# A change to a kernel

A Trainium2 kernel in raw Bass. Each change is traced through the code before it is run; then its result is given, and at the end why.

## The inputs

From the reference program:

~~~python
D_MODEL = 1024
BATCH = 1
SEQ = 256
DEPTH = 1
CHUNK = 64
N_MEM = 256
EPS = 1e-6
SB_HEADS = 8
SB_HEAD_DIM = 64
SB_WIDTH = SB_HEADS * SB_HEAD_DIM
SB_Q_BLOCK = 128
GDN_HEADS = 4
GDN_HEAD_DIM = 128
GDN_WIDTH = GDN_HEADS * GDN_HEAD_DIM
CONV_WIDTH = 4
X_HEADS = 4
X_HEAD_DIM = D_MODEL // X_HEADS
PEER_HEADS = 8
PEER_KEYS = 128
PEER_EXPERTS = PEER_KEYS * PEER_KEYS
PEER_TOPK = 16
PEER_QDIM = 256
PEER_TOKEN_BLOCK = 128
IN_SPLIT_SIZES = (SB_WIDTH, SB_WIDTH, SB_WIDTH, GDN_WIDTH, GDN_WIDTH, GDN_WIDTH, GDN_WIDTH,
                  GDN_HEADS, GDN_HEADS, D_MODEL, D_MODEL)
IN_COLS = 3 * SB_WIDTH + 4 * GDN_WIDTH + 2 * GDN_HEADS + 2 * D_MODEL
GLA_HEADS = 4
GLA_DK = 128
GLA_DV = 128
GLA_LOWRANK = 16
GLA_TAU = 16.0
GLA_QK = GLA_HEADS * GLA_DK
GLA_V = GLA_HEADS * GLA_DV
SGU_GROUPS = 4
SGU_GROUP_DIM = 128
SGU_BLOCK = 128
SGU_W = SGU_GROUPS * SGU_GROUP_DIM
PEER_DKEY = 256
PEER_NKEYS = 128
PEER_EXPERTS_2 = PEER_NKEYS * PEER_NKEYS
def setup_inputs(seed=0):
    out = dict(first_inputs(seed))
    for name, value in second_inputs(seed + 1).items():
        if name != "x":
            out[name + "_2"] = value
    return out
def setup_inputs(seed=0):
    import zlib
    import numpy as np
    out = dict(_drawn_inputs(seed))
    spreads = {}
    factors = {'g_cross': 3.327,
     'g_mem': 2.79,
     'gla_norm_g_2': 67.424,
     'sgu_ln_g_2': 154.462,
     'sgu_ln_b_2': 156.218,
     'sgu_b_2': 74.261,
     'g_peer': 3.065,
     'norm2_g_2': 21.175}
    for name, (base, spread) in spreads.items():
        noise = np.random.default_rng([zlib.crc32(name.encode()), seed]).standard_normal(out[name].shape)
        drawn = base * np.exp(spread * noise) if base else spread * noise
        out[name] = __import__('jax').numpy.asarray(drawn.astype(out[name].dtype))
    for name, factor in factors.items():
        out[name] = (out[name] * factor).astype(out[name].dtype)
    return out
~~~

## The kernel

This version passes the check below. Parts that the changes do not touch are left out, as marked.

~~~python
import numpy as np
import concourse.bass as bass
from concourse import mybir
from contextlib import ExitStack
F32 = mybir.dt.float32
F32R = mybir.dt.float32r
U32 = mybir.dt.uint32
ALU = mybir.AluOpType
ACT = mybir.ActivationFunctionType
AX = mybir.AxisListType
D = 1024
WR = 4
# ... lines 13 to 37 left out
V_IOTA = 97
V_END = 113
# ... lines 40 to 53 left out
    return np.ascontiguousarray(np.concatenate(mats, axis=1))
# ... lines 55 to 58 left out
    def up(self, *step):
        self.count += self.by
        self.values[step] = self.count
        return self.handle, self.by
    def at(self, *step):
        return self.handle, self.values.get(step, 1) if Signal.counting else self.values[step]
# ... lines 65 to 72 left out
    def take(self, use, *freed):
        n = self.n
        self.n += 1
        self.turn[use] = n
        self.freed.append(freed)
        old = self.freed[n - len(self.places)] if n >= len(self.places) else ()
        return self.place(use), [s.at(*step) for s, *step in old]
    def index(self, use):
        return (self.turn.get(use, 0) if Signal.counting else self.turn[use]) % len(self.places)
    def place(self, use):
        return self.places[self.index(use)]
def in_turn(*strands):
    heads = []
    for n, s in enumerate(strands):
        beat = next(s, None)
        if beat is not None:
            heads.append([beat, n, s])
    while heads:
        first = min(heads, key=lambda x: (x[0], x[1]))
        beat = next(first[2], None)
        if beat is None:
            heads.remove(first)
        else:
            first[0] = max(beat, first[0])
class Quiet:
    def wait_ge(self, *a):
        return self
    def then_inc(self, *a):
        return self
    def matmul(self, *a, **k):
        return self
    transpose = activation = tensor_tensor = tensor_scalar = scalar_tensor_tensor = matmul
    tensor_reduce = tensor_tensor_reduce = tensor_copy = reciprocal = memset = matmul
    max = max_index = match_replace = dma_start = indirect_dma_start = matmul
def P1(n):
    return 20 + 6.8 * n
def gdn_beat(t, x):
    if t == 0:
# ... lines 111 to 118 stand in the diff
T_LOW = {1: (768, 1.08), 2: (1681, 1.08)}
def build(nc, a):
    with ExitStack() as ctx:
        sb = lambda name, shape, dt=F32: ctx.enter_context(nc.sbuf_tensor(name, shape, dt))
# ... lines 123 to 127 left out
        VH, VL = sb("v_hi", [128, 2, VD], F32R), sb("v_lo", [128, 2, VD], F32R)
        GH, GL = sb("g_hi", [128, 2, 256], F32R), sb("g_lo", [128, 2, 256], F32R)
        AB0 = sb("ab_sb", [128, 1024])
        BIG = sb("big_sb", [128, 32768])
        AB = [AB0[:, :], BIG[:, 7168:8192]]
        WSH, WSL = sb("wsm_hi", [128, 128], F32R), sb("wsm_lo", [128, 128], F32R)
        CST = sb("cst_sb", [128, C_END * 128])
        VEC = sb("vec_sb", [128, V_END])
        X = sb("x_sb", [128, 2, D])
        NT = sb("nt_sb", [128, 4096])
        N = NT[:, 0:2048].rearrange("p (t d) -> p t d", t=2)
        TA, TB = NT[:, 2048:3072], NT[:, 3072:4096]
        SW = sb("sw_sb", [128, 2080])
        R = BIG[:, 16384:27648]
        JUNK = sb("junk_sb", [128, D], mybir.dt.bfloat16)
# ... lines 143 to 155 stand in the diff
        vec = lambda i, n=1: VEC[:, i:i + n]
        r4 = lambda ap: ap.rearrange("p (a b) -> p a b", a=4)
        c2 = lambda ap: ap.rearrange("p (c t) -> p c t", c=2)
        k8 = lambda ap: ap.rearrange("p (k t) -> p k t", k=8)
        hs = lambda ap, h: ap[:, h * 128:(h + 1) * 128]
# ... lines 161 to 171 left out
        WSM = SUB[:, 0, 0:64]
# ... lines 173 to 175 left out
        beta, y8, ay, sp8, gg, ea = [small(n, s) for n, s in ((8, "beta"), (8, "y"), (8, "ay"), (8, "sp"), (8, "gg"), (4, "ea"))]
# ... lines 177 to 182 left out
        ta3, tb3 = k8(TA), k8(TB)
# ... lines 184 to 230 left out
        vec_in, ident_in, wsm_in, cst_in, row_in, subk2_in, sguw_in, gup_in, wlr_in, sgub_in = loads = [landing(n) for n in (
            "vec_in ident_in wsm_in cst_in row_in subk2_in sguw_in gup_in wlr_in sgub_in").split()]
        x_in, mem_in, w_in, kept_in, sub_in, u_in, v_in, low_in, out_in = slots = [
            [landing(f"{n}{i}") for i in range(k)] for n, k in (
                ("x_in", 2), ("mem_in", 2), ("w_in", WR), ("kept_in", 2), ("sub_in", 2), ("u_in", UR), ("v_in", 5), ("low_in", 7), ("out", 2))]
        ring_a, ring_b, ring_c, ring_m = Ring(banks[2:4]), Ring(banks[4:6]), Ring(banks[6:8]), Ring(banks[0:2])
# ... lines 237 to 252 left out
        def sync_program(e):
# ... lines 254 to 259 left out
            def first():
                yield 0
                for t in range(2):
                    e.dma_start(X[:, t, :], a["x"][t * 128:(t + 1) * 128, :]).then_inc(*x_in[t].up("x"))
                e.dma_start(VEC[:], a["vec"]).then_inc(*vec_in.up("all"))
                e.dma_start(CST[:, 0:128], a["cst"][:, 0:128]).then_inc(*ident_in.up("all"))
                e.dma_start(WSM, a["wsm"]).then_inc(*wsm_in.up("all"))
                yield 5
                e.dma_start(CST[:, 128:], a["cst"][:, 128:]).then_inc(*cst_in.up("all"))
                for t in range(2):
                    e.dma_start(MN[:, t, :], a["mem"][t * 128:(t + 1) * 128, :]).then_inc(*mem_in[t].up("mem"))
# ... lines 271 to 274 left out
                def up(t, half_, beats):
                    for n in range(2):
                        yield beats[n]
                        chunk(("up", 1, t, half_, n), UP[1, half_] + n, (mix_p, "up", 1, t, half_, n))
# ... lines 279 to 335 left out
            def rows():
# ... lines 337 to 345 left out
                e.dma_start(SWT, a["sguw"]).then_inc(*sguw_in.up("all"))
                e.dma_start(GUP, a["gup"]).then_inc(*gup_in.up("all"))
                e.dma_start(WLR, a["wlr"]).then_inc(*wlr_in.up("all"))
                e.dma_start(SGB, a["sgub"]).then_inc(*sgub_in.up("all"))
                yield 1077
                e.wait_ge(*low_v.at("sum", 1, 1))
                e.dma_start(SUB[:, 0, :], a["subk2"]).then_inc(*subk2_in.up("all"))
# ... lines 353 to 355 left out
                yield 1570
                e.wait_ge(*norm_v.at("n3", "peer", 2, 1, 1))
                e.dma_start(ROW[0:1, :], a["rows"][R_FINAL2:R_FINAL2 + 1, :]).then_inc(*row_in.up("final", 2))
# ... lines 359 to 371 stand in the diff
                for s, (c, ts) in enumerate(STEPS):
                    b = s - 3 if s < EARLY else s - 5
                    yield T_EARLY[l][0] - 100 + s if s < 3 else T_EARLY[l][0] + T_EARLY[l][1] * (s - 2) if s < EARLY \
                        else T_VAL[l][0] - 3 + s * 0.1 if s < EARLY + 5 else T_VAL[l][0] + T_VAL[l][1] * (s - EARLY - 4)
                    if s < 2:
                        e.wait_ge(*mix_p.at("co" if l == 1 else "sq", l, 1, 3))
                        e.wait_ge(*sel_p.at("q", l, 1, 7))
                    elif s == 2:
                        e.wait_ge(*dot_a.at("act", l, 0, 7))
                    elif s < EARLY:
                        e.wait_ge(*val_p.at("early", l, s - 3))
                    elif s < EARLY + 3:
                        e.wait_ge(*val_p.at("early", l, (15, 13, 14)[s - EARLY]))
                    elif s < EARLY + 5:
# ... lines 386 to 390 left out
            def store():
                for t in range(2):
                    yield (1966, 1991)[t]
                    for h in range(2):
                        e.wait_ge(*norm_v.at("fin", 2, t, h))
                        e.dma_start(a["out"][t * 128:(t + 1) * 128, h * 512:(h + 1) * 512],
                                    X[:, t, h * 512:(h + 1) * 512]).then_inc(*out_in[t].up(h))
# ... lines 398 to 400 left out
        def tensor_program(e):
            def take(ring, use, *done):
                bank, free = ring.take(use, *done)
                for f in free:
                    e.wait_ge(*f)
                return bank
# ... lines 407 to 444 left out
            def norm_x():
                yield 8
                e.wait_ge(*ident_in.at("all"))
# ... lines 448 to 584 left out
            def stick(t):
                ring = ring_b if t else ring_c
                for grp in range(2):
                    pb = 64 * grp
# ... lines 589 to 622 left out
            def up(l, t, half_, src, beats, ready):
                for n in range(2):
                    use = ("up", l, t, half_, n)
                    w, landed = weight(use)
                    for c in range(4):
                        yield beats[n] + 0.85 * c
                        if c == 0:
                            bk = take(ring_a, use, (mix_v, "up", l, t, half_, n))
                            if n == 0:
                                for r in ready:
                                    e.wait_ge(*r)
                            e.wait_ge(*landed)
                        for k in range(4):
                            i = e.matmul(hs(bk, c), w[:, k * 512 + c * 128:k * 512 + (c + 1) * 128], src[:, k * 128:(k + 1) * 128],
                                         start=k == 0, stop=k == 3)
                    i.then_inc(*mix_p.up(*use))
# ... lines 639 to 715 left out
            def peer_norm(l, t):
                b = {(1, 0): 292, (1, 1): 508, (2, 0): 1234, (2, 1): 1446}[l, t]
                yield from transposed(ring_a, ("peer", l), t, N[:, t, :], (b, b + 1), "n3", norm_a)
# ... lines 719 to 727 stand in the diff
                        w = SP[:, kept(h), :]
                        if t == 0:
                            e.wait_ge(*kept_in[kept(h)].at(l))
                    else:
                        w, landed = weight(use)
# ... lines 733 to 759 stand in the diff
            def gates(l, t):
                T, dt = T_GATE[l, t]
                ab = gate_places(t)
                yield T
                bk = take(ring_c, ("at", l, t), (gate_a, "at", l, t))
                e.wait_ge(*dot_v.at("mu", l, t, 7))
                e.transpose(bk[:, 0:128], H[:, t, :], ident).then_inc(*gate_p.up("at", l, t))
                for j in range(32):
                    yield T + dt * j + 2
                    place = ab[j % len(ab)]
# ... lines 770 to 776 left out
            def values(l):
                for s, (c, ts) in enumerate(STEPS):
# ... lines 779 to 904 left out
        def scalar_program(e):
            def act(out, in_, func, scale=1.0, bias=0.0, **kw):
                return e.activation(out, in_, func, bias=bias, scale=scale, **kw)
            def copy(out, in_, scale=1.0):
                return act(out, in_, ACT.Copy, scale)
# ... lines 910 to 1103 left out
            def stick(t):
                ring = ring_b if t else ring_c
                for grp in range(2):
                    pb = 64 * grp
                    for kb in range(t, -1, -1):
# ... lines 1109 to 1124 left out
                        act(s, s, ACT.Exp, -1.0).then_inc(*stick_a.up("exp", t, grp, kb))
                        yield b + 1.4
                        e.wait_ge(*stick_a.at("exp", t, grp, kb))
                        act(s, s, ACT.Ln, bias=1.0).then_inc(*stick_a.up("ln", t, grp, kb))
                    for kb in range(t, -1, -1):
                        yield 100 + 14 * grp if t == 0 else 207.2 + 46 * grp + 0.8 * (1 - kb)
                        e.wait_ge(*stick_v.at("a", t, grp, kb))
                        act(ZC[t][kb], ZC[t][kb], ACT.Exp).then_inc(*stick_a.up("a", t, grp, kb))
                    yield 104.2 + 14.3 * grp if t == 0 else 234 + 34 * grp
                    e.wait_ge(*stick_p.at("out", t, grp))
                    copy(OSB[t][pb:pb + 64, :], ring.place(("stick", t, "out", grp))[pb:pb + 64, :]).then_inc(*stick_a.up("out", t, grp))
            def row(what, l, place, beat):
                yield beat
                for h in range(2):
                    e.wait_ge(*row_p.at(what, l, h))
                    copy(half(place, h), ring_c.place(("row", what, l, h))[:, :]).then_inc(*row_a.up(what, l, h))
            def mixer1(t):
# ... lines 1142 to 1155 left out
                for h in range(4):
# ... lines 1157 to 1161 left out
                    act(PP[:, h, :], ring_a.place(("score", t, n))[:, j * 256:(j + 1) * 256], ACT.Exp, 1.0 / 16, small(4, "mx", t)[:, h:h + 1],
                        accum_out=small(4, "sum", t)[:, h:h + 1]).then_inc(*cross_a.up("exp", t, h))
# ... lines 1164 to 1171 left out
            def peer_norm(l, t):
                b = {(1, 0): 282, (1, 1): 499, (2, 0): 1225, (2, 1): 1433}[l, t]
                yield from squares(("peer", l, t), X[:, t, :], (b, b + 6.8), x_added(mix_v, *(("co", 1) if l == 1 else ("sq", 2)), t))
                for h in range(2):
                    yield b + 10.8 + 0.8 * h
                    e.wait_ge(*norm_p.at("peer", l, t, h))
# ... lines 1178 to 1195 stand in the diff
                    yield T + dt * k + 3
                    g = UB[(128 * t + k) % UR]
                    if pooled(k):
                        e.wait_ge(*dot_g.at("dot", l, t, k))
                        act(g, g, ACT.Copy, accum_out=H[:, t, k:k + 1]).then_inc(*dot_a.up("dot", l, t, k))
# ... lines 1201 to 1205 left out
            def gates(l, t):
                T, dt = T_GATE[l, t]
                ab = gate_places(t)
                if t:
                    yield T - 1
# ... lines 1211 to 1213 left out
                copy(EF[:, t, :, :], c2(ring_c.place(("et", l, t))[:, 0:256])).then_inc(*gate_a.up("et", l, t))
                yield T + 0.5
                e.wait_ge(*gate_p.at("at", l, t))
                copy(GATE[:, t, :], ring_c.place(("at", l, t))[:, 0:128]).then_inc(*gate_a.up("at", l, t))
                e.wait_ge(*gate_a.now())
                gm = GM[:, 1 - t, :, :].rearrange("p c t -> p t c")
                def place_out(j):
                    if j == 0:
                        if t:
                            e.wait_ge(*dot_v.at("dot", l, 1, 127))
                            e.wait_ge(*sel_p.at("q", l, 1, 7))
# ... lines 1225 to 1241 left out
            def values(l):
                for s, (c, ts) in enumerate(STEPS):
# ... lines 1244 to 1250 left out
                    elif s == EARLY:
                        e.wait_ge(*sel_p.at("q", l, 1, 7))
# ... lines 1253 to 1341 left out
        def vector_program(e):
            def tt(out, x, y, op):
                return e.tensor_tensor(out, x, y, op)
            def ts(out, x, s1, op0, s2=None, op1=None):
                return e.tensor_scalar(out, x, s1, s2, op0, op1) if op1 is not None else e.tensor_scalar(out, x, s1, None, op0)
            def stt(out, x, s, y, op0, op1):
                return e.scalar_tensor_tensor(out, x, s, y, op0, op1)
# ... lines 1349 to 1451 left out
            def gdn(t):
# ... lines 1453 to 1548 left out
                stt(OG[t], bank("on")[:, :], vec(V_GDN), GZ[t], ALU.mult, ALU.mult).then_inc(*gdn_v.up(t, "og"))
            def stick(t):
                ring = ring_b if t else ring_c
                for grp in range(2):
                    for kb in range(t, -1, -1):
                        s, z = SPB[t][kb], ZC[t][kb]
                        if kb == t:
                            yield 90.8 + 15.5 * grp if t == 0 else 187 + 48 * grp
                            e.wait_ge(*stick_p.at("s", t, grp, kb))
                            if t == 0 and grp == 0:
                                e.wait_ge(*conv_a.at(5, 1))
                                e.wait_ge(*cst_in.at("all"))
                            if grp:
                                e.wait_ge(*stick_p.at("out", t, grp - 1))
                            tt(r4(z), r4(ring.place(("stick", t, "s", grp, kb))[:, :]), cm4(C_NEG), ALU.add).then_inc(*stick_v.up("z", t, grp, kb))
                        yield 94.8 + 15.5 * grp if t == 0 else (195 + 6.5 * (1 - kb) if grp == 0 else 238.8 + 3.6 * (1 - kb))
                        e.wait_ge(*stick_a.at("ln", t, grp, kb))
                        stt(s, z, 0.0, s, ALU.max, ALU.add).then_inc(*stick_v.up("sp", t, grp, kb))
                    for kb in range(t, -1, -1):
                        yield 99.3 + 14.5 * grp if t == 0 else 206.5 + 46 * grp + 0.7 * (1 - kb)
                        e.wait_ge(*stick_p.at("tri", t, grp, kb))
                        tt(ZC[t][kb], ring.place(("stick", t, "tri", grp, kb))[:, :], ZC[t][kb], ALU.add).then_inc(*stick_v.up("a", t, grp, kb))
            def up(l, t, half_, gates_, beats):
                for n in range(2):
                    yield beats[n]
                    use = ("up", l, t, half_, n)
                    gslice = half(gates_, n)
                    bk = ring_a.place(use)
                    e.wait_ge(*mix_p.at(*use))
                    if half_ == 0:
                        if n == 0:
                            e.wait_ge(*(mix_a.at("sg", t) if l == 1 else proj_a.at("ev", ("in2", 15))))
                        tt(half(TA, n), bk[:, :], gslice, ALU.mult).then_inc(*mix_v.up("up", l, t, 0, n))
                    else:
                        tt(gslice, bk[:, :], gslice, ALU.mult).then_inc(*mix_v.up("up", l, t, 1, n))
                        e.wait_ge(*mix_v.now())
                        tt(half(TA, n), half(TA, n), gslice, ALU.add).then_inc(*mix_v.up("mg", l, t, n))
            def square(key, t, beats):
                for n in range(2):
                    yield beats[n]
                    e.wait_ge(*mix_p.at(*key, t, 2 * n + 1))
                    tt(half(X[:, t, :], n), half(X[:, t, :], n), ring_a.place((*key, t, "out", n))[:, :], ALU.add).then_inc(*mix_v.up(*key, t, n))
            def mixer1(t):
# ... lines 1592 to 1598 left out
                mx, sm, rc = small(4, "mx", t), small(4, "sum", t), small(4, "rc", t)
                for n in range(2):
# ... lines 1601 to 1603 left out
                    e.tensor_reduce(m, ring_a.place(("score", t, n))[:, :].rearrange("p (a b) -> p a b", a=2), axis=AX.X, op=ALU.max).then_inc(
                        *cross_v.up("max", t, n))
                    e.wait_ge(*cross_v.now())
                    ts(m, m, -1.0 / 16, ALU.mult).then_inc(*cross_v.up("mx", t, n))
                    yield 255.7 + s + 2.4 * n
                    e.wait_ge(*cross_a.at("exp", t, 2 * n + 1))
                    e.reciprocal(rc[:, 2 * n:2 * n + 2], sm[:, 2 * n:2 * n + 2]).then_inc(*cross_v.up("rc", t, n))
                    e.wait_ge(*cross_v.now())
                    for h in (2 * n, 2 * n + 1):
                        ts(PP[:, h, :], PP[:, h, :], rc[:, h:h + 1], ALU.mult).then_inc(*cross_v.up("pn", t, h))
# ... lines 1614 to 1619 left out
            def weighted(what, l, t, dst, beats):
                for h in range(2):
# ... lines 1622 to 1625 left out
                    stt(half(dst, h), half(X[:, t, :], h), small(1, "r", what, l, t), half(ROW, h), ALU.mult, ALU.mult).then_inc(
# ... lines 1627 to 1631 left out
            def final(l, t):
                b = {(1, 0): 1041, (1, 1): 1076, (2, 0): 1962, (2, 1): 1988}[l, t]
                yield from mean(("fin", l, t), (b, b + 0.8))
# ... lines 1635 to 1723 stand in the diff
                    slot = (128 * t + k) % UR
                    g = UB[slot]
                    yield T + dt * k
                    if not pooled(k):
                        e.wait_ge(*u_in[slot].at(l, t, k))
                        e.tensor_tensor_reduce(g, g, N[:, t, :], 1.0, 0.0, ALU.mult, ALU.add, H[:, t, k:k + 1]).then_inc(*dot_v.up("dot", l, t, k))
                    if k % 16 == 15:
                        yield T + dt * k + 4
                        hb = H[:, t, k - 15:k + 1]
                        e.wait_ge(*dot_a.at("act", l, t, k // 16))
                        tt(hb, hb, GATE[:, t, k - 15:k + 1], ALU.mult).then_inc(*dot_v.up("mu", l, t, k // 16))
            def gates(l, t):
                T, dt = T_GATE[l, t]
                ab = gate_places(t)
                io = cm(C_IOTA)
                for j in range(32):
                    yield {1: 460, 2: 1382}[l] + 2 * j if t == 0 and j < 2 else T + dt * j
                    place = ab[j % len(ab)]
# ... lines 1742 to 1748 left out
                    else:
                        e.wait_ge(*gate_p.at("mm", l, t, j - len(ab)))
                    tt(place.rearrange("p (w j c) -> p w j c", w=2, j=4), io.unsqueeze(1).unsqueeze(1).broadcast_to([128, 2, 4, 128]),
                       EF[:, t, :, 4 * j:4 * j + 4].unsqueeze(3).broadcast_to([128, 2, 4, 128]), ALU.is_equal).then_inc(*gate_v.up("eq", l, t, j))
                    if t:
                        yield T + dt * j + 0.5
# ... lines 1755 to 1757 left out
                        for n in range(4):
                            if n not in ONACT[t]:
                                i = ts(hs(place, n), hs(place, n), GATE[:, t, 4 * j + n:4 * j + n + 1], ALU.mult)
                        i.then_inc(*gate_v.up("sc", l, t, j))
            def lows(l):
                T, dt = T_LOW[l]
                for n in range(256):
                    t, k = n // 128, n % 128
                    yield (T - 100 + 6 * n if n < 3 else T + dt * n) + 6
                    g = LSL[n % 7]
# ... lines 1768 to 1774 stand in the diff
                    if k == 1:
                        ts(dst, g, h, ALU.mult).then_inc(*low_v.up(l, t, k))
                    else:
                        stt(dst, g, h, dst, ALU.mult, ALU.add).then_inc(*low_v.up(l, t, k))
                    if k == 127:
                        e.wait_ge(*low_v.now())
                        tt(X[:, t, 0:FD], X[:, t, 0:FD], SUB[:, t, :], ALU.add).then_inc(*low_v.up("sum", l, t))
            def values(l):
                for s, (c, ts_) in enumerate(STEPS):
# ... lines 1784 to 1796 left out
                    for t in range(2):
                        if s == (127, 143)[t]:
                            for m, (n0, n1) in enumerate(MM):
# ... lines 1800 to 1802 left out
                                tt(xs, xs, sums[t][m][:, 0:n1 - n0], ALU.add).then_inc(*fin_v.up("fin", l, t, m))
            def norm_2():
# ... lines 1805 to 1808 left out
                e.wait_ge(*sguw_in.at("all"))
# ... lines 1810 to 1816 left out
            def gla(t):
# ... lines 1818 to 1823 left out
                stt(s1, s1, 0.0, s0, ALU.min, ALU.subtract).then_inc(*gla_v.up(t, "la"))
# ... lines 1825 to 1848 left out
                ts(f, ss, 1.0 / 128, ALU.mult, EPS, ALU.add).then_inc(*gla_v.up(t, "f"))
                yield at(1142)
                e.wait_ge(*gla_g.at(t))
                for h in range(4):
                    i = ts(hs(s3, h), hs(s3, h), hcol(f, h), ALU.mult)
# ... lines 1854 to 1857 left out
                tt(r4(RT[t]), r4(RT[t]), vec(V_GLA, 4).unsqueeze(2).broadcast_to([128, 4, 128]), ALU.mult).then_inc(*gla_v.up(t, "rg"))
# ... lines 1859 to 1861 left out
                if t:
                    e.wait_ge(*sel_p.at("q", 2, 0, 7))
                tt(TB[:, 0:512], bank("on")[:, :], RT[t], ALU.mult).then_inc(*gla_v.up(t, "ya"))
            def sgu(t):
                b = 1112 + 265.5 * t
                XC = SW[:, 0:512]
                sm, ss, m, r = [small(1, s, t) for s in ("ssm", "sss", "sm", "sr")]
                yield b
# ... lines 1870 to 1876 stand in the diff
                e.wait_ge(*sgu_v.now())
                ts(XC, SV2[t], sm, ALU.add).then_inc(*sgu_v.up(t, "xc"))
                yield b + 5
                e.wait_ge(*sgu_a.at(t))
                ts(m, ss, 1.0 / 512, ALU.mult, EPS, ALU.add).then_inc(*sgu_v.up(t, "m"))
# ... lines 1882 to 1885 left out
                stt(XC, XC, r, LNR[:, 0:512], ALU.mult, ALU.mult).then_inc(*sgu_v.up(t, "xr"))
                e.wait_ge(*sgu_v.now())
                tt(XC, XC, LNR[:, 512:1024], ALU.add).then_inc(*sgu_v.up(t, "vn"))
# ... lines 1889 to 1892 left out
                else:
                    e.wait_ge(*sel_p.at("q", 2, 0, 7))
                tt(TB[:, 512:1024], ring_c.place(("sgu", t))[:, :], SUT[t], ALU.mult).then_inc(*sgu_v.up(t, "yb"))
# ... lines 1896 to 1900 left out
        def gpsimd_program(e):
# ... lines 1902 to 1907 left out
            def norms():
                yield 5.5
                e.wait_ge(*vec_in.at("all"))
# ... lines 1911 to 1940 left out
            def gather(out, table, t, k):
                return e.indirect_dma_start(out, None, table, bass.IndirectOffsetOnAxis(ap=IDX[:, t, k:k + 1], axis=0))
            def rows(l, t):
                T, dt = T_GATHER[l, t]
# ... lines 1945 to 1952 stand in the diff
                        pt, pk = (n - UR) // 128, (n - UR) % 128
                        e.wait_ge(*(dot_a if pooled(pk) else dot_v).at("dot", l, pt, pk))
                    gather(UB[n % UR], a[f"u{l}"], t, k).then_inc(*u_in[n % UR].up(l, t, k))
            def dots(l, t):
                T, dt = T_DOT[l, t]
                for k in range(POOLDOT - 1, 128, POOLDOT):
                    slot = (128 * t + k) % UR
                    yield T + dt * k - 1
# ... lines 1961 to 1964 left out
            def lows(l):
                T, dt = T_LOW[l]
                for n in range(256):
                    t, k = n // 128, n % 128
                    yield T - 100 + 6 * n if n < 3 else T + dt * n
                    if n == 0:
                        e.wait_ge(*mix_p.at("co" if l == 1 else "sq", l, 1, 3))
                        e.wait_ge(*sel_p.at("q", l, 1, 7))
# ... lines 1973 to 1980 left out
            def gla(t):
                yield 1141.4 + 256 * t
                e.wait_ge(*gla_v.at(t, "f"))
                root(small(4, "gf", t), small(4, "gf", t), 4).then_inc(*gla_g.up(t))
            def sgu(t):
                yield 1117.5 + 265.5 * t
                e.wait_ge(*sgu_v.at(t, "m"))
                root(small(1, "sr", t), small(1, "sm", t), 1).then_inc(*sgu_g.up(t))
# ... lines 1989 to 2016 left out
def lay_out(i):
# ... lines 2018 to 2029 left out
    w2 = f("w_in_2")[0]
# ... lines 2031 to 2036 left out
    vec = np.zeros((128, V_END), np.float32)
# ... lines 2038 to 2077 left out
~~~

## The check

Each version is built for the chip and then run in the instruction-level simulator with its race detector on. The run must end, and the outputs must be finite and agree with the reference within bounds. A version can fail by a data race, a semaphore race, a deadlock, NaN or inf, wrong values, a read of memory that it has not written, or a refusal by the build. The simulator fills memory that was never written with NaN and refuses most reads of bytes that still belong to an earlier tile.

## Change 1, to the kernel above

~~~diff
--- before.py
+++ after.py
@@ -111,8 +111,8 @@
         return x
     return x + 222 if x < 89 else 311 + (x - 89.3) * 1.66 if x < 138 else x + 254
 T_SEL = {(1, 0): 298, (1, 1): 513, (2, 0): 1239, (2, 1): 1452}
-T_GATHER = {(1, 0): (311, 2.0), (1, 1): (567, 1.48), (2, 0): (1249, 1.78), (2, 1): (1476, 1.5)}
-T_DOT = {(1, 0): (316, 2.0), (1, 1): (575, 1.48), (2, 0): (1255, 1.78), (2, 1): (1482, 1.5)}
+T_GATHER = {(1, 0): (328, 1.9), (1, 1): (567, 1.48), (2, 0): (1268, 1.65), (2, 1): (1482, 1.46)}
+T_DOT = {(1, 0): (335, 1.9), (1, 1): (575, 1.48), (2, 0): (1275, 1.65), (2, 1): (1489, 1.46)}
 T_GATE = {(1, 0): (632, 3.75), (1, 1): (767, 1.62), (2, 0): (1573, 3.5), (2, 1): (1688, 1.65)}
 T_EARLY = {1: (755, 3.0), 2: (1688, 2.5)}
 T_VAL = {1: (823, 1.93), 2: (1745, 1.87)}
@@ -143,13 +143,12 @@
         ROW = sb("row_sb", [128, D])
         SUB = sb("sub_sb", [128, 2, 256])
         SM = sb("sm_sb", [128, 420])
-        SV = sb("sv_sb", [128, 2, 130])
-        SU = sb("su_sb", [128, 2, 96], U32)
+        SV = sb("sv_sb", [128, 2, 230])
+        SU = sb("su_sb", [128, 160], U32)
         IDX = sb("idx_sb", [128, 2, 128], U32)
         GATE = sb("gate_sb", [128, 2, 128])
         H = sb("h_sb", [128, 2, 128])
         EF = sb("ef_sb", [128, 2, 2, 128])
-        BVS = [sb("bv0_sb", [128, 17]), sb("bv1_sb", [128, 17])]
         banks = [ctx.enter_context(nc.psum_tensor(f"bank{i}", [128, 512], F32)) for i in range(8)]
         cm = lambda i: CST[:, i * 128:(i + 1) * 128]
         cm4 = lambda i: cm(i).unsqueeze(1).broadcast_to([128, 4, 128])
@@ -359,13 +358,13 @@
             def subkeys():
                 for n in range(16):
                     t, h = n // 8, n % 8
-                    yield 120 if n < 2 else T_SEL[1, t] + 16 * (h - 2) + 3 if h > 1 else 420 + 10 * h
+                    yield 120 if n < 2 else T_SEL[1, t] + 34 * (h // 2 - 1) + 4 if h > 1 else 420 + 10 * h
                     if n == 0:
                         e.wait_ge(*split_v.at("wsm", 1))
                     elif n == 1:
                         e.wait_ge(*proj_p.at("gbt"))
                     else:
-                        e.wait_ge(*sel_p.at("s", 1, (n - 2) // 8, (n - 2) % 8))
+                        e.wait_ge(*sel_p.at("s", 1, (n - 2) // 8, (n - 2) % 8 // 2))
                     e.dma_start(SUB[:, n % 2, :], a["subk1"][h]).then_inc(*sub_in[n % 2].up(t, h))
             def values(l):
                 table = a[f"vh{l}"]
@@ -719,9 +718,11 @@
             def queries(l, t):
                 T = T_SEL[l, t]
                 for h in range(8):
-                    yield T - 4 + (0, 6, 13)[h] if h < 3 else T + 16 * h - 20
+                    j = h // 2
+                    yield (T - 4 if j == 0 else T + 34 * j - 24) + 4 * (h % 2)
                     use = ("q", l, t, h)
-                    bk = take(ring_c, use, (sel_a, "qt", l, t, h))
+                    if h % 2 == 0:
+                        bk = take(ring_c, ("q", l, t, j), (sel_a, "qt", l, t, j))
                     if h == 0:
                         e.wait_ge(*norm_a.at("tab", "peer", l, t, 1))
                     if h in KEEP:
@@ -733,27 +734,27 @@
                         e.wait_ge(*landed)
                     for c in range(2):
                         for k in range(8):
-                            i = e.matmul(hs(bk, c), w[:, k * 256 + c * 128:k * 256 + (c + 1) * 128], tb3[:, k, :], start=k == 0, stop=k == 7)
+                            i = e.matmul(hs(bk, 2 * (h % 2) + c), w[:, k * 256 + c * 128:k * 256 + (c + 1) * 128], tb3[:, k, :], start=k == 0, stop=k == 7)
                     i.then_inc(*sel_p.up(*use))
             def scores(l, t):
                 T = T_SEL[l, t]
-                for h in range(8):
-                    yield T + (1, 12)[h] if h < 2 else T + 16 * h - 3
-                    QT = SW[:, h % 2 * 256:h % 2 * 256 + 256]
-                    sp = h % 2 if l == 1 else 0
-                    bk = take(ring_c, ("s", l, t, h), (sel_v, "x1", l, t, h))
-                    e.wait_ge(*sel_a.at("qt", l, t, h))
-                    if l == 1:
-                        e.wait_ge(*sub_in[sp].at(t, h))
-                    elif t == 0 and h == 0:
-                        e.wait_ge(*subk2_in.at("all"))
-                    for c in range(2):
-                        i = e.matmul(hs(bk, c), hs(QT, c), SUB[:, sp, c * 128:(c + 1) * 128], start=True, stop=True)
-                    i.then_inc(*sel_p.up("s", l, t, h))
+                for j in range(4):
+                    yield T + 5 if j == 0 else T + 34 * j - 4
+                    bk = take(ring_c, ("s", l, t, j), (sel_v, "x1", l, t, j))
+                    e.wait_ge(*sel_a.at("qt", l, t, j))
+                    for h in (2 * j, 2 * j + 1):
+                        sp = h % 2 if l == 1 else 0
+                        if l == 1:
+                            e.wait_ge(*sub_in[sp].at(t, h))
+                        elif t == 0 and h == 0:
+                            e.wait_ge(*subk2_in.at("all"))
+                        for c in range(2):
+                            i = e.matmul(hs(bk, 2 * c + h % 2), hs(SW, 2 * (h % 2) + c), SUB[:, sp, c * 128:(c + 1) * 128], start=True, stop=True)
+                    i.then_inc(*sel_p.up("s", l, t, j))
             def experts(l, t):
                 yield {(1, 0): 459, (1, 1): 753, (2, 0): 1374, (2, 1): 1686}[l, t]
                 bk = take(ring_c, ("et", l, t), (gate_a, "et", l, t))
-                e.wait_ge(*sel_v.at("ix", l, t, 7))
+                e.wait_ge(*sel_v.at("ix", l, t, 3))
                 for w in range(2):
                     i = e.transpose(hs(bk, w), EF[:, t, w, :], ident)
                 i.then_inc(*gate_p.up("et", l, t))
@@ -1178,18 +1179,21 @@
                     copy(tb3[:, 4 * h:4 * h + 4, :], r4(ring_a.place(("peer", l, t, h))[:, :])).then_inc(*norm_a.up("tab", "peer", l, t, h))
             def queries(l, t):
                 T = T_SEL[l, t]
-                for h in range(8):
-                    yield T + (0.5, 11.8)[h] if h < 2 else T + 16 * h - 3.5
-                    e.wait_ge(*sel_p.at("q", l, t, h))
-                    copy(SW[:, h % 2 * 256:h % 2 * 256 + 256], ring_c.place(("q", l, t, h))[:, 0:256]).then_inc(*sel_a.up("qt", l, t, h))
+                for j in range(4):
+                    yield T + 4 if j == 0 else T + 34 * j - 5
+                    e.wait_ge(*sel_p.at("q", l, t, 2 * j + 1))
+                    if j:
+                        e.wait_ge(*sel_p.at("s", l, t, j - 1))
+                    copy(SW[:, 0:512], ring_c.place(("q", l, t, j))[:, :]).then_inc(*sel_a.up("qt", l, t, j))
             def softmax(l, t):
                 T = T_SEL[l, t]
-                for h in range(8):
-                    yield T + 17 * h + 11
-                    F = SV[:, h % 2, :]
-                    e.wait_ge(*sel_v.at("nb", l, t, h))
-                    act(GATE[:, t, h * 16:(h + 1) * 16], BVS[h % 2][:, 0:16], ACT.Exp, bias=F[:, 128:129], accum_out=F[:, 129:130]).then_inc(
-                        *sel_a.up("ge", l, t, h))
+                for j in range(4):
+                    yield T + 34 * j + 23
+                    F = SV[:, j % 2, :]
+                    e.wait_ge(*sel_v.at("nb", l, t, j))
+                    for h in range(2):
+                        act(GATE[:, t, j * 32 + h * 16:j * 32 + (h + 1) * 16], F[:, 192 + 16 * h:208 + 16 * h], ACT.Exp,
+                            bias=F[:, 224 + h:225 + h], accum_out=F[:, 226 + h:227 + h]).then_inc(*sel_a.up("ge", l, t, j, h))
             def experts(l, t):
                 T, dt = T_DOT[l, t]
                 for k in range(128):
@@ -1635,89 +1639,101 @@
                 yield from weighted("fin", l, t, X[:, t, :], (b + 2.4, b + 3))
             def select(l, t):
                 T = T_SEL[l, t]
-                S2 = SW[:, 768:1024]
-                CD, CD2 = SW[:, 1024:1280], SW[:, 1280:1536]
-                OH = SW[:, 1536:2048].rearrange("p (w a b) -> p w a b", w=2, a=16)
-                for h in range(8):
-                    step = 0.5
-                    b = T + 17 * h + 2
-                    F, U, BV = SV[:, h % 2, :], SU[:, h % 2, :], BVS[h % 2]
-                    w2 = lambda ap: ap.rearrange("p (w a) -> p w a", w=2)
-                    vv, iif, abf = w2(F[:, 0:32]), w2(F[:, 32:64]), w2(F[:, 64:96])
-                    ii, ab, pos = w2(U[:, 0:32]), w2(U[:, 32:64]), U[:, 64:80]
-                    ef = EF[:, t, :, h * 16:(h + 1) * 16]
-                    SS = ring_c.place(("s", l, t, h))
-                    at = lambda *s: sel_v.at(*s, l, t, h)
-                    up_ = lambda *s: sel_v.up(*s, l, t, h)
-                    for c in range(2):
-                        yield b + step * c
-                        if c == 0:
-                            e.wait_ge(*sel_p.at("s", l, t, h))
-                        e.max(vv[:, c, 0:8], hs(SS, c)).then_inc(*up_("m1", c))
-                    for c in range(2):
-                        yield b + step * (2 + c)
-                        e.wait_ge(*at("m1", c))
-                        e.match_replace(hs(S2, c), vv[:, c, 0:8], hs(SS, c), -3e38).then_inc(*up_("mr", c))
-                    for c in range(2):
-                        yield b + step * (4 + c)
-                        i = e.max_index(ii[:, c, 0:8], vv[:, c, 0:8], hs(SS, c))
-                    i.then_inc(*sel_v.up("x1", l, t, h))
-                    for c in range(2):
-                        yield b + step * (6 + c)
-                        e.wait_ge(*at("mr", c))
-                        e.max(vv[:, c, 8:16], hs(S2, c)).then_inc(*up_("m2", c))
-                    for c in range(2):
-                        yield b + step * (8 + c)
-                        e.wait_ge(*at("m2", c))
-                        e.max_index(ii[:, c, 8:16], vv[:, c, 8:16], hs(S2, c)).then_inc(*up_("x2", c))
-                    yield b + step * 10
-                    tt(CD.rearrange("p (a b) -> p a b", a=16), vv[:, 0, :].unsqueeze(2).broadcast_to([128, 16, 16]),
-                       vv[:, 1, :].unsqueeze(1).broadcast_to([128, 16, 16]), ALU.add).then_inc(*up_("cd"))
-                    yield b + step * 11
-                    e.wait_ge(*at("x2", 1))
+                S2 = SW[:, 512:1024]
+                CD, CD2 = [SW[:, 1024 + 272 * i:1296 + 272 * i].rearrange("p (h c) -> p h c", h=2) for i in range(2)]
+                OH = SW[:, 1568:2080].bitcast(mybir.dt.bfloat16).rearrange("p (v k a) -> p v k a", v=4, a=16)
+                ii, pos, row_, low3 = SU[:, 0:64], SU[:, 64:96], SU[:, 96:128], SU[:, 128:160]
+                for j in range(4):
+                    beat = lambda n: T + 34 * j + 6.5 + 0.5 * n
+                    F = SV[:, j % 2, :]
+                    vv, iif, abf = F[:, 0:64], F[:, 64:128], F[:, 128:192]
+                    v4 = vv.rearrange("p (c h a) -> p c h a", c=2, h=2)
+                    BV, nb, sm, rc, e8 = F[:, 192:224], F[:, 224:226], F[:, 226:228], F[:, 228:230], abf[:, 32:64]
+                    first, rest = [lambda x, v, o=o: x[:, 16 * v + o:16 * v + o + 8] for o in (0, 8)]
+                    ef = EF[:, t, :, j * 32:(j + 1) * 32]
+                    SS = ring_c.place(("s", l, t, j))
+                    at = lambda *s: sel_v.at(*s, l, t, j)
+                    up_ = lambda *s: sel_v.up(*s, l, t, j)
+                    for v in range(4):
+                        yield beat(v)
+                        if v == 0:
+                            e.wait_ge(*sel_p.at("s", l, t, j))
+                        e.max(first(vv, v), hs(SS, v)).then_inc(*up_("m1", v))
+                    for v in range(4):
+                        yield beat(4 + v)
+                        e.wait_ge(*at("m1", v))
+                        e.match_replace(hs(S2, v), first(vv, v), hs(SS, v), -3e38).then_inc(*up_("mr", v))
+                    for v in range(4):
+                        yield beat(8 + v)
+                        i = e.max_index(first(ii, v), first(vv, v), hs(SS, v))
+                    i.then_inc(*sel_v.up("x1", l, t, j))
+                    for v in range(4):
+                        yield beat(12 + v)
+                        e.wait_ge(*at("mr", v))
+                        e.max(rest(vv, v), hs(S2, v)).then_inc(*up_("m2", v))
+                    yield beat(16)
+                    e.wait_ge(*at("m2", 3))
+                    tt(CD[:, :, 16:136].rearrange("p h (a b) -> p h a b", b=8), v4[:, 0, :, 1:16].unsqueeze(3).broadcast_to([128, 2, 15, 8]),
+                       v4[:, 1, :, 0:8].unsqueeze(2).broadcast_to([128, 2, 15, 8]), ALU.add).then_inc(*up_("cd"))
+                    yield beat(17)
+                    tt(CD[:, :, 0:16], v4[:, 0, :, 0:1].broadcast_to([128, 2, 16]), v4[:, 1, :, :], ALU.add).then_inc(*up_("cd0"))
+                    for v in range(4):
+                        yield beat(18 + v)
+                        e.max_index(rest(ii, v), rest(vv, v), hs(S2, v)).then_inc(*up_("x2", v))
+                    for h in range(2):
+                        yield beat(22 + h)
+                        e.wait_ge(*at("cd0"))
+                        e.max(first(BV, h), CD[:, h, :]).then_inc(*up_("b1", h))
+                    yield beat(24)
+                    e.wait_ge(*at("x2", 3))
                     e.tensor_copy(iif, ii).then_inc(*up_("fi"))
-                    yield b + step * 12
-                    e.wait_ge(*at("cd"))
-                    e.max(BV[:, 0:8], CD).then_inc(*up_("b1"))
-                    yield b + step * 13
-                    e.wait_ge(*at("b1"))
-                    e.match_replace(CD2, BV[:, 0:8], CD, -3e38).then_inc(*up_("br"))
-                    yield b + step * 14
-                    e.max_index(pos[:, 0:8], BV[:, 0:8], CD).then_inc(*up_("y1"))
-                    yield b + step * 15
-                    e.wait_ge(*at("br"))
-                    e.max(BV[:, 8:16], CD2).then_inc(*up_("b2"))
-                    yield b + step * 15.5
-                    e.wait_ge(*at("b2"))
-                    ts(F[:, 128:129], BV[:, 0:1], -1.0, ALU.mult).then_inc(*sel_v.up("nb", l, t, h))
-                    yield b + step * 16
-                    e.max_index(pos[:, 8:16], BV[:, 8:16], CD2).then_inc(*up_("y2"))
-                    yield b + step * 17
-                    e.wait_ge(*at("y2"))
-                    ts(ab[:, 0, :], pos, 4, ALU.logical_shift_right).then_inc(*up_("pa"))
-                    ts(ab[:, 1, :], pos, 15, ALU.bitwise_and).then_inc(*up_("pb"))
-                    yield b + step * 18
+                    for h in range(2):
+                        yield beat(25 + h)
+                        e.wait_ge(*at("b1", h))
+                        e.match_replace(CD2[:, h, :], first(BV, h), CD[:, h, :], -3e38).then_inc(*up_("br", h))
+                    for h in range(2):
+                        yield beat(27 + h)
+                        e.max_index(first(pos, h), first(BV, h), CD[:, h, :]).then_inc(*up_("y1", h))
+                    for h in range(2):
+                        yield beat(29 + h)
+                        e.wait_ge(*at("br", h))
+                        e.max(rest(BV, h), CD2[:, h, :]).then_inc(*up_("b2", h))
+                    yield beat(31)
+                    e.wait_ge(*at("b2", 1))
+                    ts(nb, BV.rearrange("p (h k) -> p h k", h=2)[:, :, 0], -1.0, ALU.mult).then_inc(*sel_v.up("nb", l, t, j))
+                    for h in range(2):
+                        yield beat(32 + h)
+                        e.max_index(rest(pos, h), rest(BV, h), CD2[:, h, :]).then_inc(*up_("y2", h))
+                    yield beat(34)
+                    e.wait_ge(*at("y2", 1))
+                    ts(row_, pos, 3, ALU.logical_shift_right).then_inc(*up_("pr"))
+                    ts(low3, pos, 7, ALU.bitwise_and).then_inc(*up_("pl"))
+                    yield beat(35)
+                    e.wait_ge(*at("pr"))
+                    ts(e8, row_, 1.0, ALU.is_equal, 8.0, ALU.mult).then_inc(*up_("e8"))
+                    ts(abf[:, 0:32], row_, -1.0, ALU.add, 0.0, ALU.max).then_inc(*up_("pa"))
+                    yield beat(36)
+                    e.wait_ge(*at("e8"))
+                    tt(abf[:, 32:64], low3, e8, ALU.add).then_inc(*up_("pb"))
+                    yield beat(37)
                     e.wait_ge(*at("pb"))
-                    e.tensor_copy(abf, ab).then_inc(*up_("pf"))
-                    yield b + step * 19
-                    e.wait_ge(*at("pf"))
-                    tt(OH, abf.unsqueeze(3).broadcast_to([128, 2, 16, 16]),
-                       vec(V_IOTA, 16).unsqueeze(1).unsqueeze(1).broadcast_to([128, 2, 16, 16]), ALU.is_equal).then_inc(*up_("oh"))
-                    yield b + step * 20
+                    tt(OH, abf.rearrange("p (v k) -> p v k", v=4).unsqueeze(3).broadcast_to([128, 4, 16, 16]),
+                       vec(V_IOTA, 16).unsqueeze(1).unsqueeze(1).broadcast_to([128, 4, 16, 16]), ALU.is_equal).then_inc(*up_("oh"))
+                    yield beat(39)
                     e.wait_ge(*at("oh"))
-                    tt(OH, OH, iif.unsqueeze(2).broadcast_to([128, 2, 16, 16]), ALU.mult).then_inc(*up_("om"))
-                    yield b + step * 21
+                    tt(OH, OH, iif.rearrange("p (v a) -> p v a", v=4).unsqueeze(2).broadcast_to([128, 4, 16, 16]), ALU.mult).then_inc(*up_("om"))
+                    yield beat(41)
                     e.wait_ge(*at("om"))
-                    e.tensor_reduce(ef, OH, axis=AX.X, op=ALU.add).then_inc(*up_("er"))
-                    yield b + step * 22
+                    e.tensor_reduce(ef, OH.rearrange("p (w h) k a -> p w (h k) a", w=2), axis=AX.X, op=ALU.add).then_inc(*up_("er"))
+                    yield beat(43)
                     e.wait_ge(*at("er"))
-                    stt(IDX[:, t, h * 16:(h + 1) * 16], ef[:, 0, :], 128.0, ef[:, 1, :], ALU.mult, ALU.add).then_inc(*sel_v.up("ix", l, t, h))
-                    yield b + step * 25
-                    gt = GATE[:, t, h * 16:(h + 1) * 16]
-                    e.wait_ge(*sel_a.at("ge", l, t, h))
-                    e.reciprocal(BV[:, 16:17], F[:, 129:130]).then_inc(*up_("rc"))
+                    stt(IDX[:, t, j * 32:(j + 1) * 32], ef[:, 0, :], 128.0, ef[:, 1, :], ALU.mult, ALU.add).then_inc(*sel_v.up("ix", l, t, j))
+                    yield beat(45)
+                    gt = GATE[:, t, j * 32:(j + 1) * 32].rearrange("p (h k) -> p h k", h=2)
+                    e.wait_ge(*sel_a.at("ge", l, t, j, 1))
+                    e.reciprocal(rc, sm).then_inc(*up_("rc"))
                     e.wait_ge(*at("rc"))
-                    ts(gt, gt, BV[:, 16:17], ALU.mult).then_inc(*sel_v.up("gf", l, t, h))
+                    tt(gt, gt, rc.unsqueeze(2).broadcast_to([128, 2, 16]), ALU.mult).then_inc(*sel_v.up("gf", l, t, j))
             def experts(l, t):
                 T, dt = T_DOT[l, t]
                 for k in range(128):
@@ -1768,7 +1784,7 @@
                     h = H[:, t, k:k + 1]
                     dst = X[:, t, 0:FD] if k % 2 == 0 else SUB[:, t, :]
                     if n == 1:
-                        e.wait_ge(*sel_p.at("s", l, 1, 7))
+                        e.wait_ge(*sel_p.at("s", l, 1, 3))
                     if k > 1:
                         e.wait_ge(*low_v.at(l, t, k - 2))
                     e.wait_ge(*low_in[n % 7].at(l, t, k))
@@ -1870,7 +1886,7 @@
                 if t == 0:
                     e.wait_ge(*proj_a.at("ev", ("in2", 1)))
                 else:
-                    e.wait_ge(*sel_p.at("s", 2, 0, 7))
+                    e.wait_ge(*sel_p.at("s", 2, 0, 3))
                 e.tensor_reduce(sm, SV2[t], axis=AX.X, op=ALU.add).then_inc(*sgu_v.up(t, "sum"))
                 e.wait_ge(*sgu_v.now())
                 ts(sm, sm, -1.0 / 512, ALU.mult).then_inc(*sgu_v.up(t, "mean"))
@@ -1945,8 +1961,8 @@
                 for k in range(128):
                     n = 128 * t + k
                     yield T + dt * k
-                    if k % 16 == 0:
-                        e.wait_ge(*sel_v.at("ix", l, t, k // 16))
+                    if k % 32 == 0:
+                        e.wait_ge(*sel_v.at("ix", l, t, k // 32))
                     if n == 0:
                         e.wait_ge(*proj_p.at("mm", ("mv", 3) if l == 1 else ("in2", 15)))
                     if n >= UR:
~~~

### Trace

1. Hunks in order, no judgement.
 - `T_GATHER`, `T_DOT`: new beats for gathers and dots; they set issue order only.
 - Buffers: `SV` grows to [128,2,230], `SU` becomes [128,160], `BVS` goes.
 - `subkeys`: new beats, waits on `s` per pair of heads.
 - Tensor `queries`/`scores`: two heads share one `ring_c` bank; scores go out four times instead of eight. `experts` waits `ix` 3.
 - Scalar `queries`/`softmax`: one 512-column copy per pair, two Exp per pair.
 - Vector `select`: rewritten for pairs, with new SW ranges, a 136-wide candidate list and a bf16 one-hot.
 - `lows`, `sgu`: waits on `s` index 3. `rows`: `ix` per 32.

2. Space. `SV` adds 2·100·4 = 800 bytes, `SU` drops 192 to 160 columns (−128), `BVS` returns 136. Net growth is 536 bytes per partition. `VD`, `C_END` and the tensors of lines 123 to 127 are unseen, so the total cannot be formed; growth is small.

3. SW ranges: QT 0:512, S2 512:1024, CD 1024:1296, CD2 1296:1568, OH 1568:2080 as 1024 bf16 elements. The one-hot needs 4·16·16 = 1024, and SW is 2080 wide, so the last byte fits. Columns 512:768 and 2048:2080 are new to `select`. Other printed users of SW are only `XC = SW[:, 0:512]`. Hidden users could exist in left-out lines; nothing printed shows one.

4. Head and half layout. Query matmul for pair head r, half c writes block 2r+c; the ACT copy keeps it; scores read `hs(SW, 2 * (h % 2) + c)` and write block 2c+r. `select` takes v = 2c+r through `c=2, h=2`. These agree for h=0 (blocks 0,1 then 0,2) and h=7 (2,3 then 1,3).

5. Does first-matmul flagging hurt with four groups in one bank? Each group runs k=0..7 to its end before the next starts, and a later `start` clears bits, not data (the Trainium skill, PSUM page). Finished sums stay. Scores are single matmuls. No harm.

6. `ring_c` turn order on the tensor queue, relative to T: q0 −4, q1 0, s(0) +5, q2 +10, q3 +14, s(1) +30, q4 +44, s(2) +64, q6 +78, s(3) +98. Bank for q(1) waits `qt` 0, copied at T+4; bank for s(1) waits `x1` 0 at about T+12. The copy for j=1 also waits `s` 0, issued before q2. So no circle appears. `x1` sits on the fourth `max_index`, the last reader of SS; match_replace is earlier on the in-order vector queue. For t=1, j=0 the copy has no `s` wait: it waits q(l,1,1), and matmuls complete in order, so s(l,0,3) has finished reading SW.

7. Sub-keys. n=2 and n=3 wait s(1,0,0); n=8 gives (6//8, 6//2) = (0,3), n=15 gives (0→t=1, 5//2=2). Each slot is overwritten only after its pair was scored, and s(j) waits both slots with the right key. Sync blocks at T+4 for s(0), which needs the weights of q1; the passing consumer beat was T+2. The chunk beats are left out.

8. Weight order. q3 moves from T+28 to T+14, q5 from T+60 to T+48, q7 from T+92 to T+82 on the tensor queue, while the hidden chunk loads are unchanged. With `WR = 4` a strong reorder against another strand's chunk could lock. The printed lines neither show such a strand nor exclude it; this remains a risk.

9. Candidates. Row 0 keeps 16, rows 1..15 keep 8 each: 16+120 = 136. Entry (a≥1, b≥8) has at least 2·9 = 18 entries no smaller counting itself, so the top 16 survives. Decode: pos 5 → row 0, a=0, b=5; pos 12 → row 1, b=4+8=12, a=max(0,0)=0; pos 16 → row 2, a=1, b=0; pos 135 → row 16, a=15, b=7. Correct.

10. Waits in decode. `pr` then `pl`; e8 waits `pr`, pb waits `e8`, whose count lies past `pl`. OH waits `pb`, past `pa`. The reciprocal waits ge with h=1. `cd0` is later than `cd`, so `b1` sees all 136 columns; `br` is per h, `b2` waits `br`; y2 follows the `b2` 1 wait. `fi` waits `x2` 3. Every same-engine read of a fresh value carries its wait.

11. Shapes and dtypes. OH operands are [128,4,16,16]; indices 0..127 and the values 0/1 are exact in bf16; one nonzero per row is summed into fp32 `ef` of [128,2,32], since 256 = 16·16 lets (h k) merge. Mixed uint32/fp32 vector inputs are converted, small integers exact. OH is written by `tensor_tensor`, so low precision is not accumulated.

12. F double buffer. ACT reads BV and nb of j; the vector waits `ge` j before rc, well before j+2 rewrites them. ACT's sm at j+2 waits `nb` j+2, after rc j. `ii` and `pos` became single, but only the vector queue touches them, and its wait on `pb` covers their readers before the next pair rewrites them. No cross-engine use is open.

13. Beats against ix. l=1: ix(0) at 298+28 = 326, dot 0 at 335; ix(1) 360, dot 32 about 396; ix(3) 428, dot 96 about 517. l=2, t=1: ix(0) 1480, dot 0 1489; ix(1) 1514, dot 32 about 1536; ix(3) 1582, dot 96 about 1629. The vector never stands on a dot whose index it has yet to issue.

14. Overlap of halves: gather (0,127) now falls at 569.3, after (1,0) at 567; dot (0,127) at 576.3, after (1,0) at 575. If these are separate strands, order swaps. Does this break a slot? Rows 127, 128 and 129 use neighbouring slots of UR with their own `u_in`; n=128 waits dot 128−UR, already issued. H, N and IDX are split by t. The swap is harmless.

15. Changed keys: `("s", l, 1, 3)` frees SUB for `lows`, `("s", 2, 0, 3)` frees SW for `sgu`; both name the last pair. `k // 32` runs 0..3, matching `ix`. `gf` has no printed reader, and `experts` uses `ix` 3. No stale printed key remains.

16. Weighing: nothing printed fails. The riskiest new access is S2/OH in SW columns 512:768 and 2048:2080, with no printed rival; between pairs, the QT overwrite is closed by `e.wait_ge(*sel_p.at("s", l, t, j - 1))`. Residual risks are a hidden SW user (race), the chunk order (hang), and space. The forecast is a pass.

Verdict before the run: it passes the check (chance of passing: 77 in 100).

### Result

The version passed the check. It also gave the right result on a Trainium2 chip.

## Why change 1 passed

A near version deadlocked:

~~~text
DeadlockException: Deadlock detected!
simulate(): machine quiescent with 30 timeline(s) still parked — deadlock:
  core 0 I-16578: parked on SemWait { wait: SyncWait { sync_type: semaphore, id: 115, ant_name: Some("gdn_v"), wait_mode: sem_ge_imm, wait_value: Some(51), wait_reg: None }, receive_overhead_ns: 29 }
  core 0 I-176: parked on SemWait { wait: SyncWait { sync_type: semaphore, id: 130, ant_name: Some("sel_p"), wait_mode: sem_ge_imm, wait_value: Some(6), wait_reg: None }, receive_overhead_ns: 0 }
[cut]
~~~

From that version to this one:

~~~diff
--- before.py
+++ after.py
@@ -112,6 +112,6 @@
     return x + 222 if x < 89 else 311 + (x - 89.3) * 1.66 if x < 138 else x + 254
 T_SEL = {(1, 0): 298, (1, 1): 513, (2, 0): 1239, (2, 1): 1452}
-T_GATHER = {(1, 0): (311, 2.0), (1, 1): (567, 1.48), (2, 0): (1249, 1.78), (2, 1): (1476, 1.5)}
-T_DOT = {(1, 0): (316, 2.0), (1, 1): (575, 1.48), (2, 0): (1255, 1.78), (2, 1): (1482, 1.5)}
+T_GATHER = {(1, 0): (328, 1.9), (1, 1): (567, 1.48), (2, 0): (1268, 1.65), (2, 1): (1482, 1.46)}
+T_DOT = {(1, 0): (335, 1.9), (1, 1): (575, 1.48), (2, 0): (1275, 1.65), (2, 1): (1489, 1.46)}
 T_GATE = {(1, 0): (632, 3.75), (1, 1): (767, 1.62), (2, 0): (1573, 3.5), (2, 1): (1688, 1.65)}
 T_EARLY = {1: (755, 3.0), 2: (1688, 2.5)}
~~~

The vector queue carries both `select` and the dots, and issues in beat order. A dot waits `u_in`; the gather that raises it waits `sel_v.at("ix", l, t, k // 32)`, raised by `select` on that same queue. So `ix` 0 must be issued before the first dot. This rule comes from the code.

Pairing the heads moves the first `ix` from T+13 (311) to T+28: 326 for (1, 0) and 1267 for (2, 0). The changed line `T_DOT = {(1, 0): (335, 1.9), ...` puts the first dots at 335 and 1275, behind it. Gathers start at 328 and 1268.

The near version kept 316 and 1255. Its vector queue meets early dots such as k = 0 at 316, before `ix` 0 at 326. The dot waits the gather, the gather waits `ix` 0, and `ix` 0 stands behind the dot: a cycle.

The message names the fallout, not the pair. By printed increments, `sel_p` counts q0, q1, s0, q2, q3, s1, so 6 is `s` for pair 1, due on tensor at 328. It was likely held behind a `gdn_v` wait, whose vector work stands behind the stuck dot. The dot itself is in the cut part or unnamed.

The trace in hindsight. The forecast was right. Step 13 decided it: it set `ix` 0 at 326 against dot 0 at 335 on the vector queue. It compared only (1, 0) and (2, 1); the uncounted pairs also hold, 541 before 575 for (1, 1) and 1267 before 1275 for (2, 0). Step 16 ranked the SW columns as riskiest and left this ordering unnamed. Steps 2, 3 and 8 left space, SW users and chunk order open on left-out lines; the pass settles that none broke this version. Step 14's "already issued" rested on the unprinted `UR`.

To carry over. When a change delays a producer on an in-order queue that also carries its indirect consumers, recompute the first beat of each for every layer and half: the consumer whose data comes back through another engine must be issued after the producer.
